# A change to a kernel

A Trainium2 kernel in Tile. Each change is traced through the code before it is run; then its result is given, and at the end why.

## The inputs

From the reference program:

~~~python
D_MODEL = 1024
BATCH = 1
SEQ = 2048
DEPTH = 1
D_MIX = D_MODEL
RWKV_WIDTH = D_MIX // 2
RWKV_HEAD_DIM = 64
RWKV_HEADS = RWKV_WIDTH // RWKV_HEAD_DIM
DECAY_LORA = 64
ICLR_LORA = 64
GATE_LORA = 128
GLA_V_WIDTH = D_MIX - RWKV_WIDTH
GLA_HEADS = 4
GLA_DV = GLA_V_WIDTH // GLA_HEADS
GLA_DK = GLA_DV // 2
GLA_K_WIDTH = GLA_HEADS * GLA_DK
GLA_GATE_LORA = 16
GLA_TAU = 16.0
GLA_CHUNK = 16
N_GROUPS = 4
EXPERTS_PER_GROUP = 8
N_EXPERTS = N_GROUPS * EXPERTS_PER_GROUP
TOP_K = 2
D_EXPERT = 512
MOE_BLOCK = 128
RMS_EPS = 1e-6
RWKV_GN_EPS = 64e-5
RWKV_SPLITS = (RWKV_WIDTH, RWKV_WIDTH, RWKV_WIDTH, DECAY_LORA, DECAY_LORA, ICLR_LORA, ICLR_LORA, GATE_LORA)
GLA_SPLITS = (GLA_K_WIDTH, GLA_K_WIDTH, GLA_V_WIDTH, GLA_GATE_LORA, GLA_GATE_LORA, GLA_V_WIDTH)
RWKV_COLS = sum(RWKV_SPLITS)
D_IN_PROJ = RWKV_COLS + sum(GLA_SPLITS)
kernel_name = 'bidir_hybrid_rwkv7_gla_hmoe'
~~~

The reference program's inputs, by name, type and shape:

~~~text
x: float32 [1, 2048, 1024]
ln1_w: float32 [1, 1024]
w_in: float32 [1, 1024, 3488]
rw_mu: float32 [1, 1920]
rw_w0_f: float32 [1, 512]
rw_w2_f: float32 [1, 64, 512]
rw_w0_b: float32 [1, 512]
rw_w2_b: float32 [1, 64, 512]
rw_a0_f: float32 [1, 512]
rw_a2_f: float32 [1, 64, 512]
rw_a0_b: float32 [1, 512]
rw_a2_b: float32 [1, 64, 512]
rw_g2: float32 [1, 128, 512]
rw_k_k: float32 [1, 512]
rw_k_a: float32 [1, 512]
rw_r_k: float32 [1, 8, 64]
rw_ln_w: float32 [1, 512]
rw_ln_b: float32 [1, 512]
gla_gw2_f: float32 [1, 16, 256]
gla_gb_f: float32 [1, 256]
gla_gw2_b: float32 [1, 16, 256]
gla_gb_b: float32 [1, 256]
gla_norm_w: float32 [1, 512]
w_out: float32 [1, 1024, 1024]
ln2_w: float32 [1, 1024]
moe_w_coarse: float32 [1, 1024, 4]
moe_b_coarse: float32 [1, 4]
moe_w_fine: float32 [1, 1024, 32]
moe_b_fine: float32 [1, 32]
moe_w_gate: float32 [1, 32, 1024, 512]
moe_w_up: float32 [1, 32, 1024, 512]
moe_w_down: float32 [1, 32, 512, 1024]
ln_f_w: float32 [1024]
~~~

## The kernel

This version passes the check below. Parts that the changes do not touch are left out, as marked.

~~~python
import math
from contextlib import ExitStack
import concourse.bass as bass
import concourse.tile as tile
from concourse import mybir
from concourse._compat import with_exitstack
from concourse.masks import make_identity
F32 = mybir.dt.float32
F16 = mybir.dt.float16
F32R = mybir.dt.float32r
I32 = mybir.dt.int32
AF = mybir.ActivationFunctionType
ALU = mybir.AluOpType
AX = mybir.AxisListType
PSUM = bass.MemoryType.PSUM
DRAM = bass.MemoryType.DRAM
T = 2048
D = 1024
NT = T // 128
CH = 64
NCH = T // CH
NP = 4
# ... lines 23 to 29 left out
NV = sum(n for _, n in VECS)
# ... lines 31 to 36 left out
def tile_kernel(ctx, tc, I, out, dbg=None, stop=99):
    nc = tc.nc
    V, S, G, P = nc.vector, nc.scalar, nc.gpsimd, nc.tensor
    dram = ctx.enter_context(tc.tile_pool(name="dram", bufs=1, space=DRAM))
    const = ctx.enter_context(tc.tile_pool(name="const", bufs=1))
# ... lines 42 to 44 left out
    sBG = dram.tile([NT, 128, 2, NP, 128], F32, name="sBG")
    sVT = dram.tile([NT, 128, 512], F32, name="sVT")
    sY = dram.tile([NT, 128, NP, 128], F32, name="sY")
# ... lines 48 to 50 left out
    sGQ = dram.tile([NT, 128, 4, 256], F32, name="sGQ")
    sGV = dram.tile([NT, 128, 512], F32, name="sGV")
    sGL = dram.tile([64, T], F32, name="sGL")
    sGM = dram.tile([128, 4, NT, 2], F32, name="sGM")
    sOG = dram.tile([NT, 128, 4, 128], F32, name="sOG")
    sGO = dram.tile([NT, 128, 512], F32, name="sGO")
    sX2 = dram.tile([NT, 128, D], F32, name="sX2")
# ... lines 58 to 66 left out
    fdec = const.tile([128, 2, NP, NCH + 1], F32, name="fdec")
# ... lines 68 to 90 left out
    for d, s in enumerate("fb"):
# ... lines 92 to 100 left out
        V.tensor_scalar(v, ss, scale, eps, op0=ALU.mult, op1=ALU.add)
        S.activation(y, v, AF.Sqrt)
        V.reciprocal(y, y)
        V.scalar_tensor_tensor(u, y, v, y, op0=ALU.mult, op1=ALU.mult)
        V.tensor_scalar(u, u, -0.5, 1.5, op0=ALU.mult, op1=ALU.add)
        V.tensor_tensor(y, y, u, op=ALU.mult)
# ... lines 107 to 112 left out
    xh = big.tile([128, 8, T], F16, name="xh")
    xl = big.tile([128, 8, T], F16, name="xl")
    def split(wh, wl, src):
        S.activation(wh, src, AF.Copy, scale=SW)
        V.scalar_tensor_tensor(wl, src, SW, wh, op0=ALU.mult, op1=ALU.subtract)
    def weights(c0, wh, wl, n=128):
        for q in range(2):
            wr = wp.tile([128, 4, 128], F32, name="wr", bufs=3)
            nc.sync.dma_start(wr[:, :, :n], I["w_in"][0, q * 512:(q + 1) * 512, c0:c0 + n].rearrange("(k p) c -> p k c", p=128))
            split(wh[:, 4 * q:4 * q + 4, 0:n], wl[:, 4 * q:4 * q + 4, 0:n], wr[:, :, :n])
    def halves(c0, bufs):
        wh = wp.tile([128, 8, 128], F16, name="wh", bufs=bufs)
        wl = wp.tile([128, 8, 128], F16, name="wl", bufs=bufs)
        weights(c0, wh, wl)
        return wh, wl
# ... lines 128 to 138 stand in the diff
            if next(gen, 0) == 0:
                return True
    pr = ExitStack()
    lo = pr.enter_context(pool("lo"))
    pch = pr.enter_context(pool("pch", 3))
    sb = pr.enter_context(pool("sb", 2))
    pm = pr.enter_context(pool("pm", 2, space=PSUM))
    def stream(cts, fin):
        wts = [halves(ct * 128, 4) for ct in cts]
        old = None
        for j in range(5):
            pf, qt = [], []
            for i in range(3):
# ... lines 152 to 158 stand in the diff
                        G.memset(p[:, 0:1], 0.0)
                    else:
                        G.tensor_copy(p[:, 0:1], old[0][i][:, 512:513])
                    pf.append(p)
                    qt.append(q)
                if j > 0:
                    po, qo = old[0][i], old[1][i]
                    if j < 4:
                        G.tensor_copy(po[:, 513:514], pf[i][:, 1:2])
                    else:
                        G.memset(po[:, 513:514], 0.0)
                    s = sb.tile([128, 512], F32, name="s")
                    G.tensor_tensor(s, po[:, 0:512], po[:, 2:514], op=ALU.add)
                    V.scalar_tensor_tensor(qo, s, hm[:, cts[i]:cts[i] + 1], qo, op0=ALU.mult, op1=ALU.add)
                if j < 4:
                    yield
            if j > 0:
                fin(j - 1, old[1])
                yield
# ... lines 178 to 181 left out
    for d, sg in ((0, 1), (1, -1)):
        for hf in range(2):
            rr = slice(64 * hf, 64 * hf + 64)
            for q, base in ((0, -1), (1, 0)):
                G.affine_select(out=mG[d][rr, 64 * q:64 * q + 64], in_=rmask[rr, 0:64], pattern=[[sg, 64]],
# ... lines 187 to 191 left out
    for i, nme in enumerate(("rw_w2_f", "rw_w2_b", "rw_a2_f", "rw_a2_b")):
# ... lines 193 to 199 left out
    def low(j, tiles):
        for i, z in enumerate(tiles[0:2]):
# ... lines 202 to 210 left out
        z = tiles[2]
        S.activation(z, z, AF.Tanh, scale=0.5)
        V.tensor_scalar(z, z, 0.5, 0.5, op0=ALU.mult, op1=ALU.add)
        for pi in range(NP):
            ps = pm.tile([128, 512], F32, name="ms")
            P.matmul(ps, g2[:, pi * 128:(pi + 1) * 128], z, start=True, stop=True)
            gs = sb.tile([128, 512], F32, name="gs")
            S.activation(gs, ps, AF.Copy)
            nc.sync.dma_start(sBG[j * 4:(j + 1) * 4, :, 0, pi, :].rearrange("c p t -> p c t"),
                              gs.rearrange("p (c t) -> p c t", t=128))
    with pool("p0", 2) as p0:
        L0 = stream((12, 13, 14), low)
        l1b = p0.tile([128, D], F32, name="l1b", bufs=1)
        nc.scalar.dma_start(l1b, bass.AP(tensor=I["ln1_w"].tensor, offset=I["ln1_w"].offset, ap=[[0, 128], [1, D]]))
        for t in range(NT):
            xt = p0.tile([128, D], F32, name="xt")
            (nc.sync if t % 2 else nc.scalar).dma_start(xt, I["x"][0, t * 128:(t + 1) * 128, :])
            sq = p0.tile([128, D], F32, name="sq", bufs=1)
            ss = p0.tile([128, 1], F32, name="ss")
            S.activation(sq, xt, AF.Square, accum_out=ss)
            rs = rsqrt(p0, ss, 1.0 / D, 1e-6)
            V.scalar_tensor_tensor(xt, xt, rs, l1b, op0=ALU.mult, op1=ALU.mult)
            o = slice(t * 128, (t + 1) * 128)
            for hf in range(2):
                pt = pm.tile([128, 512], F32, name=f"gr{hf}")
                for k in range(4):
# ... lines 237 to 244 stand in the diff
    def scan_ops(d, pi, bi, r, k, kk, lt):
        o = slice((bi % 2) * 256, (bi % 2) * 256 + 256)
        cs = slice(pi * 128, (pi + 1) * 128)
        c4 = slice(4 * bi, 4 * bi + 4)
        pz = pm.tile([128, 512], F32, name="ms")
        for i in range(2):
            P.matmul(pz[:, 256 * i:256 * i + 256], lwh[:, 2 * i + d, cs], lt[:, 2 * i + d, :], start=True, stop=False)
            P.matmul(pz[:, 256 * i:256 * i + 256], lwl[:, 2 * i + d, cs], lt[0:64, 2 * i + d, :], start=False, stop=True)
        L = sb.tile([128, 256], F32, name="L")
# ... lines 254 to 256 left out
        V.tensor_scalar(L, L, 0.5, 0.5, op0=ALU.mult, op1=ALU.add)
        V.tensor_tensor_scan(L, rmask, L, 0.0, op0=ALU.mult, op1=ALU.add)
# ... lines 259 to 261 left out
        for E, sc in ((EP, -KAP), (EM, KAP)):
            G.memset(E[:, :, 0:1], 1.0)
            S.activation(E[:, :, 1:CH + 1], sp(L), AF.Exp, scale=sc)
        V.tensor_copy(fdec[:, d, pi, bi * 4 + 1:bi * 4 + 5], EP[:, :, CH])
        kd = sb.tile([128, 256], F32, name="kd", bufs=4)
        V.tensor_scalar(kd, ta, hka[:, pi:pi + 1], oka[:, pi:pi + 1], op0=ALU.mult, op1=ALU.add)
        G.tensor_tensor(kd, kd, k[:, o], op=ALU.mult)
        O = sb.tile([128, 4, 4, CH], F32, name="O")
        lo_, hi_ = slice(0, CH), slice(1, CH + 1)
# ... lines 271 to 277 left out
        G.tensor_tensor(O[:, :, ik, :], sp(kd), eb, op=ALU.mult)
# ... lines 279 to 281 left out
    def gram(d, pi, bi, O, go):
        c4 = slice(4 * bi, 4 * bi + 4)
        gt = sa.tile([128, 4, 2, 128], F32, name="gt")
        for hh in range(2):
            rr = slice(64 * hh, 64 * hh + 64)
            pg_ = pm.tile([128, 4, 128], F32, name=f"gr{hh}")
            for c in range(4):
                P.matmul(pg_[:, c, :], O[rr, c, 0:2, :], O[rr, c, 2:4, :], start=True, stop=True)
            V.tensor_tensor(gt[:, :, hh, :], pg_, mG[d][:, None, :].to_broadcast([128, 4, 128]), op=ALU.mult)
        h2 = slice(2 * pi, 2 * pi + 2)
# ... lines 292 to 301 left out
        G.tensor_tensor(bks, O[:, :, 0:2, :].rearrange("p c a t -> p c (a t)"),
                        fdec[:, d, pi, f0:f0 + 4].unsqueeze(2).to_broadcast([128, 4, 128]), op=ALU.mult)
        return bks
    def tokmajor(d, pi, bi, bks):
        c4 = slice(4 * bi, 4 * bi + 4)
# ... lines 307 to 309 left out
        bt = sa.tile([128, 4, 128], F32, name="bt")
        S.activation(bt, pt, AF.Copy)
        nc.sync.dma_start(sBT[d][c4, :, pi, :].rearrange("c p x -> p c x"), bt)
    def inverse(d, pi, go):
        wb = sa.tile([128, 32, 32], F32, name="wb", bufs=1)
        nc.sync.dma_start(wb, sW[pi, d].rearrange("k b (i j) -> (k b) i j", j=32))
        yield
        qb = sa.tile([128, 32, 32], F32, name="qb", bufs=1)
        G.memset(qb, 0.0)
        G.memset(qb.rearrange("p a b -> p (a b)")[:, 0:1024:33], 1.0)
        tb = sa.tile([128, 16 * 16], F32, name="tb", bufs=1)
        if d == 0:
            steps = [(u, slice(0, u), slice(u, 32)) for u in range(31, 0, -1)]
        else:
            steps = [(u, slice(u + 1, 32), slice(0, u + 1)) for u in range(31)]
        for u, ra, ca in steps:
            m, n = ra.stop - ra.start, ca.stop - ca.start
            t_ = tb[:, 0:m * n].rearrange("p (a b) -> p a b", b=n)
            V.tensor_tensor(t_, wb[:, ra, u:u + 1].to_broadcast([128, m, n]), qb[:, u:u + 1, ca].to_broadcast([128, m, n]), op=ALU.mult)
            V.tensor_tensor(qb[:, ra, ca], qb[:, ra, ca], t_, op=ALU.add)
            if u % 7 == 6:
                yield
# ... lines 332 to 336 left out
        for bk in range(2):
            for hh in range(2):
                nc.sync.dma_start(dst[:, 32 * bk:32 * bk + 32, hh, 32 * bk:32 * bk + 32],
                                  qb[64 * bk + hh:64 * bk + 64:2])
        qq = []
        for i in range(2):
# ... lines 343 to 345 left out
            qq.append(z)
        src = (go, qq[0])
        yield
        yield
        for i in range(2):
            yield
            ps = pm.tile([128, 16, 32], F32, name="ms")
            for b in range(16):
                for q in range(4):
                    rr = slice(32 * q, 32 * q + 32)
                    P.matmul(ps[rr, b, :], src[0][rr, b, :], src[1][rr, b, :], start=True, stop=True)
            z = sa.tile([128, 16, 32], F32, name="zo", bufs=1)
            S.activation(z, ps, AF.Copy)
            src = (z, qq[1])
        for q in range(4):
            for hh in range(2):
                nc.sync.dma_start(
                    dst[8 * q:8 * q + 8, 32 * d:32 * d + 32, hh, 32 - 32 * d:64 - 32 * d].rearrange("c i j -> i c j"),
                    src[0][32 * q:32 * q + 32].rearrange("i (c h) j -> i c h j", h=2)[:, :, hh, :])
    G.memset(fdec[:, :, :, 0:1], 1.0)
    ready = {}
    def operands(pi):
        def fin(j, tiles):
            k, r, v = tiles
            s2 = sb.tile([128, 512], F32, name="s")
            S.activation(s2, k, AF.Square, scale=VC("rw_k_k", pi))
            ps = pm.tile([128, 512], F32, name="ms")
            P.matmul(ps, bones, s2, start=True, stop=True)
            nb = sb.tile([128, 512], F32, name="gs")
            V.tensor_scalar(nb, ps, 1e-24, None, op0=ALU.max)
# ... lines 376 to 379 left out
            ps = pm.tile([128, 512], F32, name="ms")
            for q in range(4):
                P.transpose(ps[:, q * 128:(q + 1) * 128], v[:, q * 128:(q + 1) * 128], idf)
            vt = sb.tile([128, 512], F32, name="gs")
            S.activation(vt, ps, AF.Copy)
            nc.scalar.dma_start(sVT[j * 4:j * 4 + 4, :, pi * 128:(pi + 1) * 128].rearrange("t p c -> p t c"),
                                vt.rearrange("p (t c) -> p t c", c=128))
            ready[pi, j] = (k, r, v, kk)
        return stream((4 + pi, pi, 8 + pi), fin)
# ... lines 389 to 395 stand in the diff
            V.tensor_scalar(th, th, nwg[:, h:h + 1], None, op0=ALU.mult)
            nc.sync.dma_start(sOG[j * 4:(j + 1) * 4, :, h, :].rearrange("c p t -> p c t"),
                              th.rearrange("p (c t) -> p c t", t=128))
            yield
    def decay_low():
        wc = wp.tile([128, 8, 128], F16, name="wh", bufs=4)
        weights(1920 + 1024, wc[:, :, 0:32], wc[:, :, 32:64], 32)
        for j in range(4):
            ps = pp.tile([128, 512], F32, name="ip")
# ... lines 405 to 410 stand in the diff
            S.activation(z[0:64], ps[0:64], AF.Copy, scale=IS2)
            nc.sync.dma_start(sGL[:, o], z[0:64])
            yield
    def streams():
        for pi in range(NP):
            yield from operands(pi)
        for h in range(4):
            yield from gate(h)
        yield from decay_low()
# ... lines 420 to 429 stand in the diff
        if d == 0:
            st["lt"] = sb.tile([128, 4, 256], F16, name="lt")
            nc.scalar.dma_start(st["lt"], sLT[bi])
            st["kd"] = []
        k, r, v, kk = ready[pi, bi // 2]
        O, kd = scan_ops(d, pi, bi, r, k, kk, st["lt"])
        st["kd"].append(kd)
        return O
    def bonus(pi, bi, kds):
        k, r, v, kk = ready[pi, bi // 2]
        o = slice((bi % 2) * 256, (bi % 2) * 256 + 256)
        kf, kb = kds
        G.tensor_tensor(kf, kf, kb, op=ALU.add)
        V.scalar_tensor_tensor(kf, kf, VC("rw_r_k", pi), r[:, o], op0=ALU.mult, op1=ALU.mult)
        pb = pm.tile([128, 512], F32, name="ms")
        P.matmul(pb[:, 0:256], bones, kf, start=True, stop=True)
        V.tensor_tensor(kb, pb[:, 0:256], v[:, o], op=ALU.mult)
        nc.scalar.dma_start(sBG[bi * 2:bi * 2 + 2, :, 1, pi, :].rearrange("c p t -> p c t"),
                            kb.rearrange("p (c t) -> p c t", t=128))
    O = first(*units[0])
    for u, (pi, bi, d) in enumerate(units):
        if bi == 0 and d == 0:
            gos.append([sa.tile([128, 16, 32], F32, name=f"go{z}") for z in range(2)])
# ... lines 453 to 468 stand in the diff
    CAP = 160
    NSLOT = 2048 + 128
    wcol = const.tile([128, NT, 2], F32, name="wcol")
    ovl = const.tile([1, 3, 64], I32, name="ovl")
    bcast = lambda a, n: bass.AP(tensor=a.tensor, offset=a.offset, ap=[[0, 128], [1, n]])
    p3 = ExitStack()
    c1 = p3.enter_context(pool("c1"))
    cl = p3.enter_context(pool("cl", 2))
    cw = p3.enter_context(pool("cw", 2))
    ps2 = p3.enter_context(pool("ps2", 2, space=PSUM))
    ps1 = p3.enter_context(pool("ps1", space=PSUM))
    chunk = lambda d, s: s if d == 0 else NCH - 1 - s
    N = [[c1.tile([128, 2, 2, 2, 64], F32, name=f"N{hf}{i}") for i in range(2)] for hf in range(2)]
    for hf in range(2):
        for i in range(2):
            G.memset(N[hf][i], 0.0)
    fcol = lambda d, s: s + 1 if d == 0 else NCH - 1 - s
    cur = {}
    def chain(s):
        last, second = s == NCH - 1, s >= NCH // 2
        ar, gr, bt, uv = [], [], [], []
        for d in range(2):
            c = chunk(d, s)
# ... lines 492 to 494 left out
            ar.append(z)
            z = cl.tile([128, 8, 128], F32, name=f"gr{d}")
            eng.dma_start(z, sG[d][c])
            gr.append(z)
            if not last:
                z = cl.tile([128, 8, 64], F32, name=f"bt{d}")
                eng.dma_start(z, sBT[d][c].rearrange("p q (h k) -> p (q h) k", h=2))
                bt.append(z)
            z = cl.tile([128, 8, 64], F32, name=f"uv{d}")
            G.memset(z[64 * d:64 * d + 64], 0.0)
            eng.dma_start(z[64 - 64 * d:128 - 64 * d], sVT[c // 2, 64 * (c % 2):64 * (c % 2) + 64, :].rearrange("t (h v) -> t h v", v=64))
            uv.append(z)
        if s % 2 == 0:
            cur["y"] = cw.tile([128, 2, NP, 128], F32, name="yt")
            if second:
                cur["l"] = cx.tile([128, 2, NP, 128], F32, name="yl", bufs=2)
                for d in range(2):
# ... lines 512 to 522 stand in the diff
                for d in range(2):
# ... lines 524 to 551 stand in the diff
                    for st_ in range(2):
                        for hh in range(2):
                            h = 4 * hf + 2 * h2 + hh
                            rr = slice(64 * hh, 64 * hh + 64)
                            if st_ == 0:
                                P.matmul(py[rr, d, h2, :], No[:, d, h2, hh, :], ar[d][:, h // 2, 64:128], start=True, stop=False)
                            else:
                                P.matmul(py[rr, d, h2, :], uv[d][:, h, :], gr[d][:, h, 64:128], start=False, stop=True)
            p2 = slice(2 * hf, 2 * hf + 2)
            for d in range(2):
                if second:
# ... lines 563 to 568 stand in the diff
    def post(s):
        yt = cur["y"]
        bg = cx.tile([128, 2, 2, NP * 128], F32, name="bg")
        for d in range(2):
            nc.scalar.dma_start(bg[:, d], sBG[chunk(d, s) // 2].rearrange("p a q t -> p a (q t)"))
        y2 = yt.rearrange("p d q t -> p d (q t)")
        sq = cx.tile([128, 2, 512], F32, name="sq")
        for d in range(2):
            pm = ps2.tile([128, 512], F32, name="ms")
# ... lines 578 to 585 left out
        V.tensor_tensor(y2, y2, sq, op=ALU.mult)
        for pi in range(NP):
            V.tensor_scalar(yt[:, :, pi, :], yt[:, :, pi, :], VC("rw_ln_w", pi), VC("rw_ln_b", pi), op0=ALU.mult, op1=ALU.add)
        for d in range(2):
            G.tensor_tensor(y2[:, d], y2[:, d], bg[:, d, 1], op=ALU.add)
            G.tensor_tensor(y2[:, d], y2[:, d], bg[:, d, 0], op=ALU.mult)
        return yt
    def gla_in():
        with pool("gv", side="right") as gv:
            vh = gv.tile([128, 8, 512], F16, name="vh")
            vl = gv.tile([128, 8, 512], F16, name="vl")
            for c in range(4):
                weights(1920 + 512 + c * 128, vh[:, :, c * 128:(c + 1) * 128], vl[:, :, c * 128:(c + 1) * 128])
# ... lines 599 to 609 stand in the diff
                yield
        with pool("ge", side="right") as ge:
            gw_ = ge.tile([64, 2, 256], F32, name="gw")
            V.memset(gw_, 0.0)
            for z in (0, 32):
                nc.scalar.dma_start(gw_[z:z + 16, 0, :], I["gla_gw2_f"][0])
                nc.scalar.dma_start(gw_[z + 16:z + 32, 1, :], I["gla_gw2_b"][0])
            gmask = ge.tile([128, 512], F32, name="gmask")
            V.memset(gmask, 1.0)
            V.memset(gmask.rearrange("p (c t) -> p c t", t=128)[:, :, 0:1], 0.0)
            cols = [(tl, ai) for tl in range(2) for ai in range(2)]
            wts = [halves(1920 + 256 * ai + 128 * tl, 4) for tl, ai in cols]
            un = [(tl, d) for tl in range(2) for d in range(2)]
            for j in range(4):
                c4 = slice(4 * j, 4 * j + 4)
                gl = ge.tile([64, 512], F32, name="gl")
                nc.sync.dma_start(gl, sGL[:, j * 512:(j + 1) * 512])
                A_ = ge.tile([128, 4, 512], F32, name="A")
                B_ = ge.tile([128, 4, 512], F32, name="B")
                gmx = ge.tile([128, 4, 4, 2], F32, name="gmx", bufs=2)
                for i, (tl, d) in enumerate(un):
# ... lines 631 to 637 left out
                for i, (tl, d) in enumerate(un):
                    a, b = A_[:, i], B_[:, i]
                    G.tensor_tensor(b, b, a, op=ALU.subtract)
# ... lines 641 to 644 left out
                        src = a3
                    else:
                        V.tensor_scalar(gmx[:, i, :, 1], a3[:, :, 127], -1.0, None, op0=ALU.mult)
                        G.tensor_tensor(b, b, a, op=ALU.subtract)
                        src = b3
                    V.tensor_copy(gmx[:, i, :, 0], src[:, :, 63])
                    V.tensor_tensor(b3, src, gmx[:, i, :, 0:1].to_broadcast([128, 4, 128]), op=ALU.subtract)
                    for hh in range(2):
                        nc.sync.dma_start(sGM[64 * d:64 * d + 64, 2 * tl + hh, c4], gmx[64 * hh:64 * hh + 64, i])
# ... lines 654 to 660 stand in the diff
                        for hh in range(2):
                            nc.sync.dma_start(
                                sGQ[c4, 64 * d:64 * d + 64, 2 * tl + hh, ai * 128:ai * 128 + 128].rearrange("c p t -> p c t"),
                                qs[64 * hh:64 * hh + 64, :].rearrange("p (c t) -> p c t", t=128))
                    yield
    pgl = ExitStack()
    def gla():
        gb = pgl.enter_context(pool("gb", side="right"))
        gw = pgl.enter_context(pool("gw", 2, side="right"))
# ... lines 670 to 674 left out
        G.affine_select(out=mF, in_=ones, pattern=[[1, 128]], compare_op=ALU.is_ge, fill=0.0, base=0, channel_multiplier=-1)
        G.affine_select(out=mB, in_=ones, pattern=[[-1, 128]], compare_op=ALU.is_ge, fill=0.0, base=0, channel_multiplier=1)
        gm = gb.tile([128, 4, NT, 2], F32, name="gm")
        gf = gb.tile([128, NT, 4], F32, name="gf")
        St = gb.tile([128, NT, 4, 128], F32, name="St")
        nc.sync.dma_start(gm, sGM)
        gmid, gend = (gm[:, :, :, i].rearrange("p h c -> p c h") for i in range(2))
        lo_, hi_ = slice(0, NT - 1), slice(1, NT)
        f, b = slice(0, 64), slice(64, 128)
        V.memset(gf, 0.0)
        V.tensor_tensor(gf[f, lo_], gmid[f, hi_], gmid[f, lo_], op=ALU.subtract)
        V.tensor_tensor(gf[f, lo_], gf[f, lo_], gend[f, lo_], op=ALU.add)
        V.tensor_tensor(gf[b, hi_], gmid[b, lo_], gmid[b, hi_], op=ALU.subtract)
        V.tensor_tensor(gf[b, hi_], gf[b, hi_], gend[b, lo_], op=ALU.subtract)
        S.activation(gf, gf, AF.Exp, scale=1.0 / 16)
        V.memset(St[f, 0], 0.0)
        V.memset(St[b, NT - 1], 0.0)
        def gla_state(j):
            c = NT - 1 - j
            kt = gw.tile([128, 4, 128], F32, name="w0")
            nc.sync.dma_start(kt[f], sGQ[j, f, :, 128:256])
            nc.sync.dma_start(kt[b], sGQ[c, b, :, 128:256])
            vf = gw.tile([128, 4, 128], F32, name="vf")
            vb = gw.tile([128, 4, 128], F32, name="w3")
            nc.scalar.dma_start(vf, sGV[j].rearrange("p (h v) -> p h v", v=128))
            nc.scalar.dma_start(vb, sGV[c].rearrange("p (h v) -> p h v", v=128))
            pk = gps.tile([128, 4, 128], F32, name="ga")
            for h in range(4):
# ... lines 703 to 708 stand in the diff
                P.matmul(pu[b, h, :], kr[:, h, 64:128], vb[:, h, :], start=True, stop=True)
            tm = gw.tile([128, 4, 128], F32, name="w2")
            V.tensor_tensor(tm[f], pu[f], St[f, j], op=ALU.add)
            V.tensor_tensor(tm[b], pu[b], St[b, c], op=ALU.add)
            G.tensor_tensor(St[f, j + 1], tm[f], gf[f, j].unsqueeze(2).to_broadcast([64, 4, 128]), op=ALU.mult)
            G.tensor_tensor(St[b, c - 1], tm[b], gf[b, c].unsqueeze(2).to_broadcast([64, 4, 128]), op=ALU.mult)
        gl2 = {}
        def gla_out(c):
            if c % 2 == 0:
                gl2["o"] = gw.tile([128, 2, 512], F32, name="o2")
                gl2["r"] = gw.tile([128, 2, 512], F32, name="r2")
            o2, r2 = gl2["o"], gl2["r"]
            qk = gw.tile([128, 4, 256], F32, name="qk")
            nc.sync.dma_start(qk, sGQ[c])
            vt = gw.tile([128, 4, 128], F32, name="vf")
            nc.scalar.dma_start(vt, sGV[c].rearrange("p (h v) -> p h v", v=128))
            pf = gps.tile([128, 4, 128], F32, name="ga")
            pb = gps.tile([128, 4, 128], F32, name="ga")
            for h in range(4):
                P.matmul(pf[:, h, :], qk[f, h, 128:256], qk[f, h, 0:128], start=True, stop=True)
                P.matmul(pb[:, h, :], qk[b, h, 128:256], qk[b, h, 0:128], start=True, stop=True)
            at = gw.tile([128, 4, 128], F32, name="w0")
            ab = gw.tile([128, 4, 128], F32, name="w1")
# ... lines 732 to 737 stand in the diff
                P.matmul(po[:, h, :], St[:, c, h, :], qk[:, h, 0:128], start=False, stop=True)
            po2 = po.rearrange("p h t -> p (h t)")
# ... lines 740 to 745 stand in the diff
            if c % 2 == 1:
                S.activation(r2, r2, AF.Ln)
                S.activation(r2, r2, AF.Exp, scale=-0.5)
                for q in range(2):
                    og = gw.tile([128, 512], F32, name="w3")
                    nc.sync.dma_start(og, sOG[c - 1 + q].rearrange("p h t -> p (h t)"))
                    V.tensor_tensor(o2[:, q], o2[:, q], r2[:, q], op=ALU.mult)
# ... lines 753 to 771 stand in the diff
    cx = p3.enter_context(pool("cx"))
    if stop <= 2:
        nc.sync.dma_start(dbg["sMX"], sGO.rearrange("c p (h t) -> c p h t", h=4))
        p3.close()
        return
    p4 = ExitStack()
    q1 = p4.enter_context(pool("q1", side="right"))
    qs = p4.enter_context(pool("qs", 2, space=PSUM, side="right"))
    woh = q1.tile([128, 8, D], F32R, name="woh")
    wol = q1.tile([128, 8, D], F32R, name="wol")
    with pool("q0", 2, side="right") as q0:
        emp = q0.tile([128, NSLOT // 128 * 32], I32, name="emp")
        G.memset(emp, 4 * T)
        nc.sync.dma_start(sT.rearrange("(p a) e -> p (a e)", p=128), emp)
        for k in range(8):
            wr = q0.tile([128, D], F32, name="wor")
            nc.scalar.dma_start(wr, I["w_out"][0, k * 128:(k + 1) * 128, :])
            S.activation(woh[:, k, :], wr, AF.Copy)
            V.tensor_tensor(wol[:, k, :], wr, woh[:, k, :].bitcast(F32), op=ALU.subtract)
# ... lines 791 to 801 left out
    G.iota(io32, pattern=[[1, 32]], base=0, channel_multiplier=0, allow_small_or_imprecise_dtypes=True)
    idt = q1.tile([128, NT, 2], I32, name="idt")
    G.iota(idt, pattern=[[256, NT], [1, 2]], base=0, channel_multiplier=2)
# ... lines 805 to 807 left out
    G.affine_select(out=trih, in_=oneh, pattern=[[1, 128]], compare_op=ALU.is_ge, fill=0.0, base=-1, channel_multiplier=-1)
# ... lines 809 to 813 left out
    def first_max(src, mx, io, n, w):
        eq = qr.tile([128, GR4, 8], F32, name="eq")[:, :, 0:n]
        V.tensor_tensor(eq, src, mx.unsqueeze(2).to_broadcast([128, GR4, n]), op=ALU.is_lt)
        V.scalar_tensor_tensor(eq, eq, 64.0, io[:, None, 0:n].to_broadcast([128, GR4, n]), op0=ALU.mult, op1=ALU.add)
        ix = qr.tile([128, GR4], F32, name=f"ix{w}")
        V.tensor_reduce(ix, eq, axis=AX.X, op=ALU.min)
        oh = qr.tile([128, GR4, 8], F32, name=f"oh{w}")[:, :, 0:n]
        V.tensor_tensor(oh, io[:, None, 0:n].to_broadcast([128, GR4, n]), ix.unsqueeze(2).to_broadcast([128, GR4, n]), op=ALU.is_equal)
        return oh, ix
    def route(t0, lg):
        bc = lambda z, n: z.unsqueeze(2).to_broadcast([128, GR4, n])
        V.tensor_tensor(lg, lg, brt[:, None, :].to_broadcast([128, GR4, 36]), op=ALU.add)
        c, f = lg[:, :, 0:4], lg[:, :, 4:36]
        cm = qr.tile([128, GR4], F32, name="cm")
        V.tensor_reduce(cm, c, axis=AX.X, op=ALU.max)
        ec = qr.tile([128, GR4, 4], F32, name="ec")
        V.tensor_tensor(ec, c, bc(cm, 4), op=ALU.subtract)
        S.activation(ec, ec, AF.Exp)
        pg = qr.tile([128, GR4], F32, name="pg")
        V.tensor_reduce(pg, ec, axis=AX.X, op=ALU.add)
        og, gi = first_max(c, cm, io32, 4, 0)
        fs4 = qr.tile([128, GR4, 8, 4], F32, name="fs4")
        for j in range(GR4):
            V.tensor_tensor(fs4[:, j], f[:, j].rearrange("p (g e) -> p e g", e=8),
                            og[:, j][:, None, :].to_broadcast([128, 8, 4]), op=ALU.mult)
        fs = qr.tile([128, GR4, 8], F32, name="fs")
        V.tensor_reduce(fs, fs4, axis=AX.X, op=ALU.add)
        m1 = qr.tile([128, GR4], F32, name="m1")
        m2 = qr.tile([128, GR4], F32, name="m2")
        V.tensor_reduce(m1, fs, axis=AX.X, op=ALU.max)
        o1, i1 = first_max(fs, m1, io32, 8, 1)
        V.scalar_tensor_tensor(fs, o1, -3.0e38, fs, op0=ALU.mult, op1=ALU.add)
        V.tensor_reduce(m2, fs, axis=AX.X, op=ALU.max)
        o2, i2 = first_max(fs, m2, io32, 8, 2)
        V.tensor_tensor(m2, m2, m1, op=ALU.subtract)
        S.activation(m2, m2, AF.Exp)
        V.scalar_tensor_tensor(pg, m2, 1.0, pg, op0=ALU.add, op1=ALU.mult)
# ... lines 851 to 853 left out
        for ix in (i1, i2):
            V.scalar_tensor_tensor(ix, gi, 8.0, ix, op0=ALU.mult, op1=ALU.add)
            o = qr.tile([128, GR4, 32], F16, name=f"OH{len(oh)}")
            V.tensor_tensor(o, io32[:, None, :].to_broadcast([128, GR4, 32]), bc(ix, 32), op=ALU.is_equal)
            oh.append(o)
        ob = qr.tile([128, GR4, 32], F16, name="ob")
        V.tensor_tensor(ob, oh[0], oh[1], op=ALU.add)
# ... lines 861 to 867 left out
        for k, ix in enumerate((i1, i2)):
# ... lines 869 to 875 left out
            for j in range(GR4):
                ins = G.indirect_dma_start(out=sTf, out_offset=bass.IndirectOffsetOnAxis(ap=pi_[:, j:j + 1], axis=0),
                                           in_=idt[:, order[t0 + j], k:k + 1], in_offset=None)
                for o in scat:
                    tc.declare_no_dep(ins.ins, o.ins, reason="places of different tokens")
                scat.append(ins)
    order = []
    def outproj(t, yr):
        pos = len(order)
        order.append(t)
        gx = q2.tile([128, 4, 128], F32, name="gx")
        nc.sync.dma_start(gx, sGO[t].rearrange("p (h t) -> p h t", t=128))
        xt = q2.tile([128, D], F32, name="xo")
        nc.scalar.dma_start(xt, I["x"][0, t * 128:(t + 1) * 128, :])
        mh = q2.tile([128, 8, 128], F32R, name="mh")
        ml = q2.tile([128, 8, 128], F32R, name="ml")
        for z, o in ((gx, slice(4, 8)), (yr, slice(0, 4))):
            S.activation(mh[:, o], z, AF.Copy)
            V.tensor_tensor(ml[:, o], z, mh[:, o].bitcast(F32), op=ALU.subtract)
# ... lines 895 to 905 stand in the diff
        ss = q2.tile([128, 1], F32, name="ss")
        S.activation(h2, xt, AF.Square, accum_out=ss)
        rs = rsqrt(q2, ss, 1.0 / D, 1e-6)
        V.scalar_tensor_tensor(h2, xt, rs, l2b, op0=ALU.mult, op1=ALU.mult)
        hh = q2.tile([128, 2, D], F16, name="hh")
        S.activation(hh[:, 0], h2, AF.Copy, scale=SW)
        V.scalar_tensor_tensor(hh[:, 1], h2, SW, hh[:, 0], op0=ALU.mult, op1=ALU.subtract)
        nc.sync.dma_start(sH[t * 128:(t + 1) * 128, :], hh.rearrange("p a d -> p (a d)"))
        hT = q2.tile([128, 8, 128], F32, name="hT", bufs=1)
        for hf in range(2):
            pt = ps2.tile([128, 4, 128], F32, name="ms")
# ... lines 917 to 922 stand in the diff
        if pos % GR4 == 0:
            cur["lg"] = qr.tile([128, GR4, 36], F32, name="lg")
# ... lines 925 to 936 stand in the diff
        V.scalar_tensor_tensor(nbk, cnt, float(CAP + 128 * j), nbk, op0=ALU.is_gt, op1=ALU.add)
    on32 = q1.tile([128, 32], F32, name="on32")
    V.memset(on32, 1.0)
    pend = q1.tile([128, 32], F32, name="pend")
    V.tensor_tensor_scan(pend, on32, nbk, 0.0, op0=ALU.mult, op1=ALU.add)
    iob = q1.tile([128, 64], F32, name="iob")
    G.iota(iob, pattern=[[1, 64]], base=0, channel_multiplier=0, allow_small_or_imprecise_dtypes=True)
    p3.close()
    q3 = p4.enter_context(pool("q3"))
    le = q3.tile([1, 64, 32], F32, name="le")
    V.tensor_tensor(le, pend[0:1, None, :].to_broadcast([1, 64, 32]), iob[0:1, :].unsqueeze(2).to_broadcast([1, 64, 32]), op=ALU.is_le)
# ... lines 948 to 950 left out
    V.tensor_tensor(le, le, nbk[0:1, None, :].to_broadcast([1, 64, 32]), op=ALU.mult)
# ... lines 952 to 955 left out
    V.tensor_copy(ov[:, 2, :], pend[0:1, 31:32].to_broadcast([1, 64]))
# ... lines 957 to 965 left out
    with ExitStack() as p5:
# ... lines 967 to 970 left out
        ms = p5.enter_context(tc.tile_pool(name="ms", bufs=2, space=PSUM))
# ... lines 972 to 986 left out
        for n in range(4):
            G.memset(qtr[32 * n:32 * n + 32, :], n)
        idq = m1_.tile([128, 32], I32, name="idq")
        V.tensor_scalar(idq, idr, 4, None, op0=ALU.mult)
        V.tensor_tensor(idq, idq, qtr.to_broadcast([128, 32]), op=ALU.add)
        sY4 = sYb.rearrange("r (q c) -> (r q) c", q=4)
        ysc = []
        def scatter(dst, ix, src, bound):
            ins = G.indirect_dma_start(out=dst, out_offset=bass.IndirectOffsetOnAxis(ap=ix, axis=0), in_=src, in_offset=None,
# ... lines 996 to 998 left out
            ysc.append(ins)
        def weights_of(e, dyn=False):
            res = []
            for i, (nme, kt) in enumerate((("moe_w_gate", 4), ("moe_w_up", 4), ("moe_w_down", 2))):
                src = I[nme][0, e] if not dyn else I[nme][0, bass.ds(e, 1)].rearrange("o k f -> (o k) f")
                prt = []
                for c in range(2):
                    wr = wq.tile([128, 2048], F32, name="wr")
                    (nc.sync if c else nc.scalar).dma_start(
                        wr.rearrange("p (k f) -> p k f", k=kt),
                        src[c * kt * 128:(c + 1) * kt * 128, :].rearrange("(k p) f -> p k f", p=128))
# ... lines 1010 to 1013 left out
                    prt.append(tuple(z.rearrange("p (k f) -> p k f", k=kt) for z in (wh, wl)))
                res.append(prt)
            return res
        def expert(wts, tk, sc, tk2=None, sc2=None):
            nt = 128 if tk2 is None else 160
            xg = mw.tile([128, 2 * D], F16, name="xg")
            G.indirect_dma_start(out=xg, out_offset=None, in_=sH[:, :], in_offset=bass.IndirectOffsetOnAxis(ap=tk, axis=0))
            if tk2 is not None:
                x2 = mw.tile([32, 2 * D], F16, name="xg2")
                G.indirect_dma_start(out=x2, out_offset=None, in_=sH[:, :], in_offset=bass.IndirectOffsetOnAxis(ap=tk2, axis=0))
# ... lines 1024 to 1036 left out
            for m in range(4):
                pg = ms.tile([128, 2, 160], F32, name="gu")
                for i in range(2):
                    j = 0
                    for a, hf in ((0, 0), (0, 1), (1, 0)):
                        for k in range(8):
                            P.matmul(pg[:, i, 0:nt], wts[i][k // 4][a][:, k % 4, m * 128:(m + 1) * 128], hT[:, hf, k, 0:nt],
# ... lines 1044 to 1052 left out
            for n in range(2):
                pd = ms.tile([128, 512], F32, name="dn")
                j = 0
                for a, b in ((ah, 0), (al, 0), (ah, 1)):
                    for m in range(4):
                        P.matmul(pd, a[:, m, 0:128], wts[2][m // 2][b][:, m % 2, n * 512:(n + 1) * 512], start=(j == 0), stop=(j == 11))
# ... lines 1059 to 1062 left out
            if tk2 is not None:
                pd = ms.tile([128, 256], F32, name="dr", bufs=1)
                j = 0
                for a, b in ((ah, 0), (al, 0), (ah, 1)):
                    for m in range(4):
                        for n in range(4):
                            P.matmul(pd[32 * n:32 * n + 32, :], a[:, m, 128:160], wts[2][m // 2][b][:, m % 2, n * 256:(n + 1) * 256],
# ... lines 1070 to 1085 left out
    with tc.tile_pool(name="f1", bufs=1) as f1, tc.tile_pool(name="f2", bufs=3) as f2:
        lfb = f1.tile([128, D], F32, name="lfb")
        nc.scalar.dma_start(lfb, bcast(I["ln_f_w"], D))
        for t in range(NT):
            xt = f2.tile([128, D], F32, name="xf")
            nc.scalar.dma_start(xt, sX2[t])
            yt = f2.tile([128, 2, D], F32, name="yf")
            nc.sync.dma_start(yt, sYb[t * 256:(t + 1) * 256, :].rearrange("(p k) d -> p k d", k=2))
            V.scalar_tensor_tensor(xt, yt[:, 0], wcol[:, order.index(t), 0:1], xt, op0=ALU.mult, op1=ALU.add)
            V.scalar_tensor_tensor(xt, yt[:, 1], wcol[:, order.index(t), 1:2], xt, op0=ALU.mult, op1=ALU.add)
            ss = f2.tile([128, 1], F32, name="sf")
            S.activation(yt[:, 0], xt, AF.Square, accum_out=ss)
# ... lines 1098 to 1105 left out
def kernel(**inputs):
# ... lines 1107 to 1109 left out
    from concourse import mybir as _mybir
    from concourse.bass_utils import run_bass_kernel_spmd as _run
# ... lines 1112 to 1118 left out
    for i, (shape, dtype) in enumerate(_OUTS):
        dt = _mybir.dt.from_np(_np.dtype(dtype))
        outs.append(nc.dram_tensor(f"out_{i}_dram", shape, dt, kind="ExternalOutput").ap())
# ... lines 1122 to 1125 left out
~~~

## The check

Each version is built for the chip and then run in the instruction-level simulator with its race detector on. The run must end, and the outputs must be finite and agree with the reference within bounds. A version can fail by a data race, a semaphore race, a deadlock, NaN or inf, wrong values, a read of memory that it has not written, or a refusal by the build. The simulator fills memory that was never written with NaN and refuses most reads of bytes that still belong to an earlier tile. Tile gives a tile its slot at its first write; tiles of one tag take their slots in the order in which the code first writes them, while other ready work may be reordered; a deadlock over slots is found when the kernel is built.

## Change 1, to the kernel above

~~~diff
--- before.py
+++ after.py
@@ -128,11 +128,11 @@
     def block(wt, j):
         ps = pp.tile([128, 512], F32, name="ip")
         o = slice(j * 512, (j + 1) * 512)
-        i = 0
-        for w, xx in ((wt[0], xh), (wt[0], xl), (wt[1], xh)):
+        for i, (w, xx) in enumerate(((wt[0], xh), (wt[0], xl), (wt[1], xh))):
             for k in range(8):
-                P.matmul(ps, w[:, k, :], xx[:, k, o], start=(i == 0), stop=(i == 23))
-                i += 1
+                P.matmul(ps, w[:, k, :], xx[:, k, o], start=(i + k == 0), stop=(i == 2 and k == 7))
+            if i < 2:
+                yield
         return ps
     def pull(gen, n=1):
         for _ in range(n):
@@ -152,7 +152,7 @@
                 if j < 4:
                     p = lo.tile([128, 514], F32, name=f"pf{i}", bufs=2)
                     q = pch.tile([128, 512], F32, name=f"ch{i}")
-                    ps = block(wts[i], j)
+                    ps = yield from block(wts[i], j)
                     S.activation(p[:, 1:513], ps, AF.Copy, scale=IS2)
                     S.activation(q, ps, AF.Identity, scale=oms[:, cts[i]:cts[i] + 1])
                     if j == 0:
@@ -237,8 +237,8 @@
                     c = (hf * 4 + k) * 128
                     P.transpose(pt[:, k * 128:(k + 1) * 128], xt[:, c:c + 128], idf)
                 split(xh[:, hf * 4:hf * 4 + 4, o], xl[:, hf * 4:hf * 4 + 4, o], pt.rearrange("p (k t) -> p k t", t=128))
-            if t % 4 == 3:
-                pull(L0, 3 if t == 3 else 4)
+            if t > 3:
+                pull(L0, 2 + t % 2)
         for _ in L0:
             pass
     sa = pr.enter_context(pool("sa", 2))
@@ -389,7 +389,7 @@
     def gate(h):
         wt = halves(1920 + 1056 + h * 128, 4)
         for j in range(4):
-            ps = block(wt, j)
+            ps = yield from block(wt, j)
             th = sb.tile([128, 512], F32, name="gs")
             S.activation(th, ps, AF.Tanh, scale=0.5 * IS2)
             V.scalar_tensor_tensor(th, th, 1.0, ps, op0=ALU.add, op1=ALU.mult)
@@ -405,6 +405,7 @@
             o = slice(j * 512, (j + 1) * 512)
             for k in range(8):
                 P.matmul(ps[0:64], wc[:, k, 0:64], xh[:, k, o], start=(k == 0), stop=False, skip_group_check=True)
+            yield
             for k in range(8):
                 P.matmul(ps[0:32], wc[:, k, 0:32], xl[:, k, o], start=False, stop=(k == 7), skip_group_check=True)
             z = sb.tile([128, 512], F32, name="gs")
@@ -420,10 +421,9 @@
     gos, inv = [], []
     A = streams()
     def fill(u):
-        pull(A, 1)
         for g in [g for u0, g in inv if u0 <= u]:
-            pull(g, 1)
-    pull(A, 8)
+            pull(g)
+    pull(A, 21)
     units = [(pi, bi, d) for pi in range(NP) for bi in range(8) for d in range(2)]
     st = {}
     def first(pi, bi, d):
@@ -453,16 +453,21 @@
         kds = st["kd"]
         if u + 1 < len(units):
             On = first(*units[u + 1])
+        pull(A)
         bks = gram(d, pi, bi, O, gos[pi][d])
         if d == 1:
             bonus(pi, bi, kds)
+        pull(A)
         fill(u)
         tokmajor(d, pi, bi, bks)
+        if d == 0:
+            pull(A)
         O = On
         if bi == 7 and d == 1:
             inv += [(u + 1 + 7 * z, inverse(z, pi, gos[pi][z])) for z in range(2)]
     for u in range(len(units), len(units) + 20):
         fill(u)
+        pull(A, 2)
     for _ in A:
         pass
     pr.close()
@@ -512,11 +517,10 @@
                     nc.scalar.dma_start(cur["l"][:, d], sY[chunk(d, s) // 2])
         yt = cur["y"]
         col = lambda d: slice(64 * (chunk(d, s) % 2), 64 * (chunk(d, s) % 2) + 64)
-        for hf in range(2):
-            heads = range(4 * hf, 4 * hf + 4)
-            No, Nn = N[hf][s % 2], N[hf][(s + 1) % 2]
+        def state_out(hf):
+            No = N[hf][s % 2]
             px = ps2.tile([128, 4, 64], F32, name="xu")
-            for h in heads:
+            for h in range(4 * hf, 4 * hf + 4):
                 for d in range(2):
                     P.matmul(px[64 * d:64 * d + 64, h % 4, :], ar[d][:, h // 2, 0:64],
                              No[:, d, (h // 2) % 2, h % 2, :], start=True, stop=False)
@@ -524,28 +528,34 @@
                     P.matmul(px[64 * d:64 * d + 64, h % 4, :], gr[d][:, h, 0:64], uv[d][:, h, :], start=False, stop=True)
             xs = cw.tile([128, 4, 64], F32, name="xs")
             S.activation(xs, px, AF.Copy)
+            return xs
+        def solve(hf, xs):
             pu = ps2.tile([128, 4, 64], F32, name="xu")
-            for h in heads:
+            for h in range(4 * hf, 4 * hf + 4):
                 for d in range(2):
                     br = slice(64 * d, 64 * d + 64)
                     P.matmul(pu[br, h % 4, :], gr[d][br, h, 0:64], xs[br, h % 4, :], start=True, stop=True)
             S.activation(uv[0][0:64, 4 * hf:4 * hf + 4, :], pu[0:64], AF.Copy)
             V.tensor_copy(uv[1][64:128, 4 * hf:4 * hf + 4, :], pu[64:128])
-            if not last:
-                tn = cw.tile([128, 2, 2, 64], F32, name="tn")
-                for d in range(2):
-                    for hh in range(2):
-                        rr = slice(64 * hh, 64 * hh + 64)
-                        G.tensor_tensor(tn[rr, d], No[rr, d, :, hh, :],
-                                        fdec[rr, d, 2 * hf:2 * hf + 2, fcol(d, s)].unsqueeze(2).to_broadcast([64, 2, 64]), op=ALU.mult)
-                pn = ps1.tile([128, 2, 2, 64], F32, name="pn")
-                for d in range(2):
-                    for h in heads:
-                        rr = slice(64 * (h % 2), 64 * (h % 2) + 64)
-                        P.matmul(pn[rr, d, (h // 2) % 2, :], bt[d][:, h, :], uv[d][:, h, :], start=True, stop=True)
+        def decayed(hf):
+            tn = cw.tile([128, 2, 2, 64], F32, name="tn")
+            for d in range(2):
                 for hh in range(2):
                     rr = slice(64 * hh, 64 * hh + 64)
-                    V.tensor_tensor(Nn[rr, :, :, hh, :], tn[rr], pn[rr], op=ALU.add)
+                    G.tensor_tensor(tn[rr, d], N[hf][s % 2][rr, d, :, hh, :],
+                                    fdec[rr, d, 2 * hf:2 * hf + 2, fcol(d, s)].unsqueeze(2).to_broadcast([64, 2, 64]), op=ALU.mult)
+            return tn
+        def update(hf, tn):
+            pn = ps1.tile([128, 2, 2, 64], F32, name="pn")
+            for d in range(2):
+                for h in range(4 * hf, 4 * hf + 4):
+                    rr = slice(64 * (h % 2), 64 * (h % 2) + 64)
+                    P.matmul(pn[rr, d, (h // 2) % 2, :], bt[d][:, h, :], uv[d][:, h, :], start=True, stop=True)
+            for hh in range(2):
+                rr = slice(64 * hh, 64 * hh + 64)
+                V.tensor_tensor(N[hf][(s + 1) % 2][rr, :, :, hh, :], tn[rr], pn[rr], op=ALU.add)
+        def outputs(hf):
+            No = N[hf][s % 2]
             py = ps1.tile([128, 2, 2, 64], F32, name="py")
             for d in range(2):
                 for h2 in range(2):
@@ -563,6 +573,21 @@
                     V.tensor_tensor(yt[:, d, p2, col(d)], py[:, d], cur["l"][:, d, p2, col(d)], op=ALU.add)
                 else:
                     S.activation(yt[:, d, p2, col(d)], py[:, d], AF.Copy)
+        xs, tn = [], []
+        for hf in range(2):
+            xs.append(state_out(hf))
+            yield
+        for hf in range(2):
+            solve(hf, xs[hf])
+            if not last:
+                tn.append(decayed(hf))
+            yield
+        for hf in range(2):
+            if not last:
+                update(hf, tn[hf])
+                yield
+            outputs(hf)
+            yield
         if s % 2 == 1 and not second:
             for d in range(2):
                 nc.sync.dma_start(sY[chunk(d, s) // 2], yt[:, d])
@@ -599,11 +624,11 @@
             for t in range(NT):
                 o = slice(t * 128, (t + 1) * 128)
                 ps = pp.tile([128, 512], F32, name="ip")
-                i = 0
-                for xx, w in ((xh, vh), (xl, vh), (xh, vl)):
+                for i, (xx, w) in enumerate(((xh, vh), (xl, vh), (xh, vl))):
                     for kt in range(8):
-                        P.matmul(ps, xx[:, kt, o], w[:, kt, :], start=(i == 0), stop=(i == 23))
-                        i += 1
+                        P.matmul(ps, xx[:, kt, o], w[:, kt, :], start=(i + kt == 0), stop=(i == 2 and kt == 7))
+                    if i < 2:
+                        yield
                 vs = gv.tile([128, 512], F32, name="vs", bufs=2)
                 S.activation(vs, ps, AF.Copy, scale=IS2)
                 nc.scalar.dma_start(sGV[t], vs)
@@ -654,7 +679,7 @@
                 S.activation(A_, B_, AF.Exp, scale=1.0 / 16)
                 S.activation(B_, B_, AF.Exp, scale=-1.0 / 16)
                 for n, (tl, ai) in enumerate(cols):
-                    ps = block(wts[n], j)
+                    ps = yield from block(wts[n], j)
                     for d in range(2):
                         qs = ge.tile([128, 512], F32, name="qs", bufs=4)
                         V.scalar_tensor_tensor(qs, ps, IS2 * (1.0 if ai else 0.125), (A_, B_)[ai][:, 2 * tl + d], op0=ALU.mult, op1=ALU.mult)
@@ -703,6 +728,7 @@
                 P.transpose(pk[:, h, :], kt[:, h, :], idf)
             kr = gw.tile([128, 4, 128], F32, name="w1")
             S.activation(kr, pk, AF.Copy)
+            yield
             pu = gps.tile([128, 4, 128], F32, name="ga")
             for h in range(4):
                 P.matmul(pu[f, h, :], kr[:, h, 0:64], vf[:, h, :], start=True, stop=True)
@@ -732,6 +758,7 @@
             V.tensor_tensor(at, pf, mF[:, None, :].to_broadcast([128, 4, 128]), op=ALU.mult)
             V.tensor_tensor(ab, pb, mB[:, None, :].to_broadcast([128, 4, 128]), op=ALU.mult)
             G.tensor_tensor(at, at, ab, op=ALU.add)
+            yield
             po = gps.tile([128, 4, 128], F32, name="ga")
             for h in range(4):
                 P.matmul(po[:, h, :], vt[:, h, :], at[:, h, :], start=True, stop=False)
@@ -740,6 +767,7 @@
             sq = gw.tile([128, 512], F32, name="w2")
             S.activation(sq, po2, AF.Square)
             S.activation(o2[:, c % 2], po2, AF.Copy)
+            yield
             pv = gps.tile([128, 512], F32, name="ga")
             P.matmul(pv, ones, sq, start=True, stop=True)
             V.tensor_scalar(r2[:, c % 2], pv, 1.0 / 128, 1e-6, op0=ALU.mult, op1=ALU.add)
@@ -753,19 +781,21 @@
                     G.tensor_tensor(o2[:, q], o2[:, q], og, op=ALU.mult)
                 nc.scalar.dma_start(sGO[c - 1:c + 1].rearrange("c p x -> p c x"), o2)
         for j in range(NT - 1):
-            gla_state(j)
+            yield from gla_state(j)
             yield
         for j in range(NT):
-            gla_out(j)
+            yield from gla_out(j)
             yield
     def beside():
         yield from gla_in()
         pxs.close()
         yield from gla()
     F = beside()
+    n = 0
     for s in range(NCH // 2):
-        chain(s)
-        pull(F, 4)
+        for _ in chain(s):
+            n += 1
+            pull(F, 2 if n % 2 else 1)
     for _ in F:
         pass
     pgl.close()
@@ -895,11 +925,10 @@
         ks = list(range(4, 8)) + list(range(4))
         for n in range(2):
             ps = qs.tile([128, 512], F32, name="po")
-            i = 0
-            for a, w in ((mh, woh), (ml, woh), (mh, wol)):
-                for k in ks:
-                    P.matmul(ps, a[:, k, :], w[:, k, n * 512:(n + 1) * 512], start=(i == 0), stop=(i == 23))
-                    i += 1
+            for i, (a, w) in enumerate(((mh, woh), (ml, woh), (mh, wol))):
+                for j, k in enumerate(ks):
+                    P.matmul(ps, a[:, k, :], w[:, k, n * 512:(n + 1) * 512], start=(i + j == 0), stop=(i == 2 and j == 7))
+                yield
             V.tensor_tensor(xt[:, n * 512:(n + 1) * 512], ps, xt[:, n * 512:(n + 1) * 512], op=ALU.add)
         nc.sync.dma_start(sX2[t], xt)
         h2 = q2.tile([128, D], F32, name="h2", bufs=1)
@@ -917,6 +946,7 @@
             for k in range(4):
                 P.transpose(pt[:, k, :], h2[:, (hf * 4 + k) * 128:(hf * 4 + k + 1) * 128], idf)
             S.activation(hT[:, hf * 4:hf * 4 + 4, :], pt, AF.Copy)
+        yield
         pl_ = ps2.tile([128, 36], F32, name="ms")
         for k in range(8):
             P.matmul(pl_, hT[:, k, :], wrt[:, k, :], start=(k == 0), stop=(k == 7))
@@ -925,12 +955,20 @@
         V.tensor_copy(cur["lg"][:, pos % GR4, :], pl_)
         if pos % GR4 == GR4 - 1:
             route(pos - GR4 + 1, cur["lg"])
+    def tiles():
+        while len(order) < NT:
+            if todo:
+                yield from outproj(*todo.pop(0))
+            yield
+    todo, B = [], tiles()
     for s in range(NCH // 2, NCH):
-        chain(s)
+        for _ in chain(s):
+            pull(B)
         if s % 2:
             yt = post(s)
-            for d in range(2):
-                outproj(chunk(d, s) // 2, yt[:, d])
+            todo += [(chunk(d, s) // 2, yt[:, d]) for d in range(2)]
+    for _ in B:
+        pass
     nbk = q1.tile([128, 32], F32, name="nbk")
     V.memset(nbk, 0.0)
     for j in range((T - CAP + 127) // 128):
~~~

### Trace

1. The hunks in order:
   - `block` becomes a generator with two yields and holds one `ip` PSUM tile.
   - `stream` uses `yield from`; its tags include `pf{i}` and `ch{i}`.
   - The phase-0 pull of `L0` becomes `2 + t % 2` for t > 3, against columns of `xh`/`xl`.
   - `gate` delegates to `block`, and `decay_low` gains a yield between its two matmul loops.
   - `fill` no longer pulls A. The first pull is 21, then 3 per even unit and 2 per odd unit, with 2 per trip in the tail.
   - `chain` becomes a generator of `state_out`, `solve`, `decayed`, `update` and `outputs`; tags `xu`, `xs`, `tn`, `pn`, `py`.
   - `gla_in`, `gla_state` and `gla_out` gain yields, with tags `ip`, `ga`, `w0`..`w3`. F is pulled inside `chain`.
   - `outproj` becomes a generator (`po`, `ms`, `hT`) run from `tiles()` over the list `todo`, which holds `yt` views.

2. Accumulation flags. `start=(i + k == 0)` is true only for i=0, k=0, and `stop=(i == 2 and k == 7)` only for the 24th matmul. The `outproj` form with `j` over `ks` has the same first and last. Does work issued during a yield disturb an open group? Each group owns its live PSUM tile, and PSUM tiles are padded to a bank. The Trainium skill's PSUM page says `first_mm` clears bits only in the bank of its own output, so matmuls between the parts touch other banks. A uses `ip` sequentially, and F later does the same, so no second `ip` group opens before the first ends. Closed.

3. Phase 0: does L0 read `xh` columns not yet written? Yields of `stream`: j=0 gives 3 × (2+1) = 9; j=1, 2, 3 give 9 plus one after `fin`; j=4 gives 1; the total is 40. So j=1 starts in segment 10, j=2 in 20, j=3 in 30. Cumulative pulls: t=4: 2, t=5: 5, t=6: 7, t=7: 10, t=11: 20, t=15: 30. Segment 10 needs t=4..7, and the pull at t=7 follows both `split` calls of that trip. Segment 20 falls at t=11 and segment 30 at t=15, likewise after the split. At t=6 the count is 7, still j=0. It fits exactly, with no early read.

4. Phase 1: is `ready[pi, j]` set before `first` looks it up? Per pi, `fin` runs in segments 19, 29, 39 and 40. Pulls after m units: P(m) = 5·(m//2) + 3·(m%2). `first(*units[v])` runs in iteration v-1 before its pulls, so the count is 21 + P(v-1).
   - v=0: 21 against 19.
   - v=4: 21 + 8 = 29 against 29.
   - v=8: 39 against 39.
   - v=12: 49 against 40.
   - v=16: 21 + 38 = 59 against 40 + 19 = 59.
   - v=60: 21 + P(59) = 21 + 148 = 169 against 160.

   Each 16 units supply 40 pulls and each pi takes 40 segments, so the pattern repeats for all four. No missing key.

5. Could `ch{i}`, three slots, need a slot whose readers come later in the code? Tile n = 4·pi + j is first written by `S.activation(q, ps...)`, two segments after its block starts: segments 3, 12, 22, 32, 43, 52, 62, 72, 83. The last reader of `ch1` and `ch2` is `bonus` of unit 4n+3, reached after 21 + P(4n+3) + 1 = 10n + 30 segments; `ch0` is last read before that, in `scan_ops` of that unit. Tile 3 takes tile 0's slot in segment 32, after 30; tile 4: 43 after 40; tile 5: 52 after 50; tile 6: 62 after 60; tile 8: 83 after 80. Every reuse follows its last reader, so no slot cycle.

6. `kk`: its allocation is in lines left out. Its segments are 19, 29, 39, 40, 59, and `scan_ops` last takes it at count 10n + 26. With two slots, tile 3 (40) follows tile 1's last use (36) and tile 4 (59) follows tile 2's (46). So with two slots the new order is safe.

7. Other tags crossed by A's new suspension points: `pf{i}` has two slots and needs only j and j-1. `s` and `gs` are taken and consumed between yields in `stream`, `fin`, `gate` and `decay_low` (there `z` comes after the new yield). `wh` has four slots; a stream's last matmul is in segment 38 and the next weights come in 41. `fill` still pulls each inverse once per unit. A holds 160 + 48 + 8 = 216 segments; 21 + 160 + 40 = 221 pulls plus the draining loop finish it before `pr.close()`.

8. `chain` dataflow. `state_out(1)` now runs before `solve(0)`. Does it need what `solve(0)` writes? It reads `uv[d][:, h, :]` for h=4..7 only, and `solve(0)` writes heads 0..3. For its own heads it reads the zeros of `G.memset` and the DMA'd half; `solve(1)` overwrites the zeros later, as within one half before. `update` and `outputs` follow both solves. `decayed` and `outputs` read `N[hf][s % 2]` while `update` writes the other buffer, so moving `update` before or after `outputs` changes nothing. Values hold.

9. `chain` slots: two `xs` live at once in `cw`, two slots; the next step's first `xs` comes after `solve(0)` of this one. Four `xu` in sequence, each read by its copy before the slot returns. Two `tn` in two slots. `pn` and `py` have one slot each and are consumed in the function that fills them. No cycle.

10. F: `kr`, `at`, `o2` and `sq` live across the new yields, but only F uses the `ga` and `w*` tags, and statement order inside F is unchanged. `pxs.close()` still follows all of `gla_in`, and the loop drains F before `pgl.close()`. Closed by `for _ in F`.

11. Riskiest: `todo` holds `yt`, a `cw` tag with two slots. A normal chain yields 2 + 2 + 4 = 8, so a pair gives 16 pulls; one `outproj` yields 6 + 1 and `tiles` one more, so two take 16. After `post(17)`, pull 1 in chain 18 starts the first and pull 9, at chain 19's start, the second; each reads `yr` into `mh`/`ml` before its first yield. Chain 20 then reuses that slot. The last chain yields 6, so at `post(31)` the second `outproj` is suspended after its last matmul with only `po` held; `post` uses `ms` and another `yt`. The draining loop finishes it and two more.

12. Does `tiles` end and keep order? Eight posts give 16 entries, and `while len(order) < NT` is tested only after an `outproj` ends. `pos` is local, `order` grows one at a time, and `route` runs within the fourth of a group, so `order[t0 + j]` exists. `hT`, one slot, crosses a yield inside a single sequential generator. `cnt` is complete before the `nbk` loop because of `for _ in B`.

13. No buffers were added, so space is unchanged. No fault was found. The tightest accesses are the `xh` reads at t=7, 11 and 15 and the `ready` lookups at v=4 and v=16, closed by `pull(L0, 2 + t % 2)` and `pull(A, 21)` counts that match exactly. The forecast is a pass; residual doubt lies in the omitted lines.

Verdict before the run: it passes the check (chance of passing: 93 in 100).

### Result

The version passed the check.

## Why change 1 passed

A near version read memory that it had not written, or went out of bounds:

~~~text
RuntimeError: Attempt to read data for sbuf tensor xh_145 (id: 19) accessed memory that's partially uninitialized
~~~

From that version to this one:

~~~diff
--- before.py
+++ after.py
@@ -238,5 +238,5 @@
                     P.transpose(pt[:, k * 128:(k + 1) * 128], xt[:, c:c + 128], idf)
                 split(xh[:, hf * 4:hf * 4 + 4, o], xl[:, hf * 4:hf * 4 + 4, o], pt.rearrange("p (k t) -> p k t", t=128))
-            if t > 2:
+            if t > 3:
                 pull(L0, 2 + t % 2)
         for _ in L0:
~~~

The version holds because L0 never starts column block j before `split` has filled it. Each `block` yields twice and `stream` once more, so j=0 takes nine segments. Segments 10, 20 and 30 begin j=1, 2 and 3, and `o = slice(j * 512, (j + 1) * 512)` spans four tiles t.

With `if t > 3:` and `pull(L0, 2 + t % 2)`, the totals are 2, 5, 7, 10 at t=4 to 7, then 20 at t=11 and 30 at t=15. Segment 10 therefore runs at t=7, after that trip's `split`. The fit is exact, with no trip to spare.

The near version has `if t > 2:`. It pulls 3 at t=3 and its totals are 3, 5, 8, 10 at t=3 to 6. Segment 10 then runs at t=6 and its first matmuls read `xh[:, k, 512:1024]`, while columns 896 to 1023 wait for t=7. The message names `xh_145` as "partially uninitialized", which fits; the matmul itself is not named, so this one is likely.

The rule is the checker's: most reads of never-written bytes are refused, this one among them, as the message shows. The segment counts come from the code.

On a chip. No chip run of this version is shown, and a pass in the simulator leaves that open.

The trace in hindsight. The forecast was right. Step 3 decided it; its totals recount correctly, and the near version, which by the same count reaches segment 10 one trip earlier, fails on `xh`.

Step 11 is false in "after its last matmul with only `po` held": the `pl_` matmuls are still to come, and `xt` is held too, since it is added to `ps` next. Step 12 is false in "tested only after an `outproj` ends": the condition is also tested at the first pull and after every empty-list yield, as in chains 16 and 17. Step 13 names only v=4 and v=16 as the tight `ready` lookups; by step 4's own count v=8, with 39 against 39, is as tight. None of these alters the outcome.

Step 6 rested on the left-out allocation of `kk`, and step 12 on left-out lines for `cnt`. The pass leaves no failure there in the simulator; the exact slot count of `kk` stays unseen.

To carry over. When a producer loop pulls a generator that has been given more yields, recount which segment first reads each column block and check that the pull reaching it comes after the write of that block's last tile.
